# Two-layer trunk of modulated feed-forward and recurrent pooling mixer blocks

A Trainium2 kernel in raw Bass, and a series of changes to it. Each change is traced through the code, then its result is given.

The kernel streams weights in 78 units per layer through three slots: the sync queue loads `raw`, the scalar engine writes the rounded high part `w_hi`, and the vector engine writes the remainder `w_lo`. The tensor engine multiplies both parts with split activations and accumulates in eight PSUM banks. Each layer runs an up and a down phase, a mixer with pooling windows and a linear recurrence, and a second up and down phase; a normalisation follows each of the three blocks, and the GpSimd queue rescales `x` beside each but the last of the kernel. The order between engines rests on counting semaphores: `w_landed`, `hi_split`, `lo_split` and `units_done` carry a unit through its slot, and `ready(eng, g)` means that `lo_split` has reached `g + 1`.

## The inputs

The reference program's inputs, by name, type and shape:

~~~text
x_prompt: float32 [1, 256, 1024]
x_sample: float32 [8, 1, 1024]
state_pool: float32 [2, 8, 15, 512]
state_conv: float32 [2, 8, 3, 512]
state_rglru: float32 [2, 8, 512]
c_prompt: float32 [1, 1024]
c_sample: float32 [8, 1024]
w_ada: float32 [2, 1024, 9216]
b_ada: float32 [2, 9216]
ffn1_wgu: float32 [2, 1024, 5376]
ffn1_wdown: float32 [2, 2688, 1024]
w_in: float32 [2, 1024, 1536]
w_out: float32 [2, 1024, 1024]
w_pool: float32 [2, 4, 128, 128]
pool_scale: float32 [2, 512]
conv_w: float32 [2, 4, 512]
conv_b: float32 [2, 512]
w_rg_a: float32 [2, 8, 64, 64]
b_rg_a: float32 [2, 512]
w_rg_x: float32 [2, 8, 64, 64]
b_rg_x: float32 [2, 512]
lru_lambda: float32 [2, 512]
ffn2_wgu: float32 [2, 1024, 5376]
ffn2_wdown: float32 [2, 2688, 1024]
ln_g: float32 [2, 3, 1024]
ln_b: float32 [2, 3, 1024]
~~~

## The kernel

This version passes the check below. Parts that the changes do not touch are left out, as marked.

~~~python
from contextlib import ExitStack
import concourse.bass as bass
from concourse import mybir
from concourse.alu_op_type import AluOpType as ALU
ACT = mybir.ActivationFunctionType
F32 = mybir.dt.float32
F32R = mybir.dt.float32r
AX_X = mybir.AxisListType.X
P = 128
SLOTS = 3
ADA_SLOTS = 4
WINDOWS = (2, 4, 8, 16)
class Own:
    def __init__(self, eng, sem):
        self.eng, self.sem, self.n = eng, sem, 0
    def did(self, ins):
        ins.then_inc(self.sem, 1)
        self.n += 1
    def wait(self):
        self.eng.wait_ge(self.sem, self.n)
    def then(self, ins):
        self.did(ins)
        self.wait()
def trunk(nc: bass.Bass, x_prompt, x_sample, state_pool, state_conv, state_rglru, c_prompt, c_sample,
          w_ada, b_ada, ffn1_wgu, ffn1_wdown, w_in, w_out, w_pool, pool_scale, conv_w, conv_b,
          w_rg_a, b_rg_a, w_rg_x, b_rg_x, lru_lambda, ffn2_wgu, ffn2_wdown, ln_g, ln_b,
          y_prompt, y_sample, pool_prompt, conv_prompt, h_prompt, pool_sample, conv_sample, h_sample):
    DEPTH, D, _ = w_in.shape
    TP = x_prompt.shape[1]
    B = x_sample.shape[0]
    T = TP + B
    DT = D // P
    FT = ffn1_wdown.shape[1] // P
    WT = pool_scale.shape[1] // P
    BUF = state_pool.shape[2]
    CW = conv_w.shape[1]
    NMOD = w_ada.shape[2] // D
    HD = w_rg_a.shape[2]
    C = 1 + B
    ALPHA = (2 * DEPTH) ** 0.25
    EPS = 1e-5 / ALPHA ** 2
    LRU_C = 8.0
    assert (DEPTH, TP, B, DT, FT, WT, CW, HD, BUF) == (2, 256, 8, 8, 21, 4, 4, 64, 15)
    UP_UNITS, DOWN_UNITS, IN_UNITS, OUT_UNITS = FT, 12, 6, 6
    UNITS = 2 * (UP_UNITS + DOWN_UNITS) + IN_UNITS + OUT_UNITS
    UP = (0, UP_UNITS + DOWN_UNITS + IN_UNITS + OUT_UNITS)
    DOWN = (UP[0] + UP_UNITS, UP[1] + UP_UNITS)
    IN = DOWN[0] + DOWN_UNITS
    OUT = IN + IN_UNITS
    ALL_UNITS = DEPTH * UNITS
    OUT_PLAN = [(0, 2, 0), (2, 3, 0), (5, 3, 0), (0, 2, 1), (2, 3, 1), (5, 3, 1)]
    def width(g):
        u = g % UNITS
        if OUT <= u < UP[1]:
            return 4 * OUT_PLAN[u - OUT][1] * P
        if DOWN[0] <= u < IN or u >= DOWN[1]:
            return 14 * P
        return 16 * P
    S1, SC1, G1, S2, SC2, G2, S3, SC3, G3 = range(NMOD)
    CHUNKS = 4
    HALVES = 2
    VECTORS = DEPTH * NMOD
    AFTER = {2: 9, 3: 15, 4: 20, 5: 26, 9: 57, 10: 65, 12: 85, 13: 93, 14: 101}
    FIRST_HALF = {AFTER[a]: a for a in AFTER}
    LOAD_BEHIND = {2: (4, 4), 3: (15, 16), 4: (21, 22), 5: (26, 27), 6: (32, 33), 7: (38, 38), 8: (45, 46),
                   9: (50, 51), 10: (63, 64), 11: (71, 72), 12: (82, 83), 13: (91, 92), 14: (99, 100), 15: (107, 108),
                   16: (116, 116), 17: (123, 124)}
    BEHIND = {}
    for a, units in LOAD_BEHIND.items():
        for h, u in enumerate(units):
            BEHIND.setdefault(u, []).append((a, h))
    SLICE = 2 * P
    SLICES = D // SLICE
    N_BIAS = 3
    N_ROWS = 9
    N_HEADS = 5
    STATS = 3 * DEPTH
    MODS = 3 * DT + 2
    HIGHS = 3 * (DT + 1) + 2
    with ExitStack() as ctx:
        def sb(name, shape, dt=F32, c=ctx):
            return c.enter_context(nc.sbuf_tensor(name, shape, dt))
        def sem(name):
            return ctx.enter_context(nc.semaphore(name))
        raw = sb("raw", [P, SLOTS, 16 * P])
        w_hi = sb("w_hi", [P, SLOTS, 16 * P], F32R)
        w_lo = sb("w_lo", [P, SLOTS, 16 * P], F32R)
        ada_raw = sb("ada_raw", [P, ADA_SLOTS, 2 * D])
        x = sb("x", [P, DT, T])
        z = sb("z", [P, DT, T])
        with ExitStack() as c0:
            m_hi = sb("m_hi", [P, DT, T], F32R, c0)
        sqs = sb("sqs", [P, DT, T])
        m_lo = sb("m_lo", [P, DT, T], F32R)
        with ExitStack() as c1:
            h_hi = sb("h_hi", [P, FT, T], F32R, c1)
            h_lo = sb("h_lo", [P, FT, T], F32R, c1)
# ... lines 98 to 147 left out
        small = sb("small", [P, WT, B])
        h0 = sb("h0", [P, DEPTH, WT, B])
        wp = sb("wp", [P, WT, P])
        wg = sb("wg", [P, 2, WT, P])
        bank = [ctx.enter_context(nc.psum_tensor(f"bank{i}", [P, 512], F32)) for i in range(8)]
        MEAN, VAR = 4, 5
        ROWS = 2
        GATES = ((0, 0, 4), (0, 1, 5), (1, 0, 0), (1, 1, 1), (0, 2, 2), (0, 3, 3), (1, 2, 0), (1, 3, 1))
        def bias_mod(l):
            return pT[:, l, 0:NMOD * DT].rearrange("p (v m) -> p v m", v=NMOD)
        def ln_g_of(l, i):
            return pT[:, l, (NMOD + i) * DT:(NMOD + i + 1) * DT]
        def ln_b_of(l, i):
            return pT[:, l, (NMOD + 3 + i) * DT:(NMOD + 4 + i) * DT]
        def q_of(l, i):
            return qT[:, l, WT * i:WT * (i + 1)]
        def taps_of(l):
            return qT[:, l, WT:5 * WT].rearrange("p (k m) -> p k m", k=CW)
        PSC, CB, BA, BX, LAM = 0, 5, 6, 7, 8
        c8, nc8 = sp[:, 0], sp[:, 1]
        x_landed = sem("x_landed")
        c_landed = sem("c_landed")
        param_landed = [sem(f"param_landed{l}") for l in range(DEPTH)]
        w_landed = [sem(f"w_landed{i}") for i in range(SLOTS)]
        ada_landed = [sem(f"ada_landed{i}") for i in range(ADA_SLOTS)]
        stored = sem("stored")
        rows_stored = sem("rows_stored")
        y_stored = sem("y_stored")
        consts = sem("consts")
        lo_split = sem("lo_split")
        units_done = sem("units_done")
        tile_done = sem("tile_done")
        gate_read = sem("gate_read")
        up_read = sem("up_read")
        evicted = sem("evicted")
        ada_used = sem("ada_used")
        pick_ready = sem("pick_ready")
        hi_split = sem("hi_split")
        gate_done = sem("gate_done")
        h_hi_done = sem("h_hi_done")
        h_ready = sem("h_ready")
        scaled = sem("scaled")
        m_hi_done = sem("m_hi_done")
        m_ready = sem("m_ready")
        part_ready = sem("part_ready")
        mod_out = sem("mod_out")
        slice_part = sem("slice_part")
        slice_out = sem("slice_out")
        slice_read = sem("slice_read")
        bias_out = sem("bias_out")
        bias_landed = sem("bias_landed")
        heads_landed = sem("heads_landed")
        mod_read = sem("mod_read")
        prep_out = sem("prep_out")
        prep_read = sem("prep_read")
        first_sum = sem("first_sum")
        shift_out = sem("shift_out")
        sums_ready = sem("sums_ready")
        mean_out = sem("mean_out")
        var_out = sem("var_out")
        centred = sem("centred")
# ... lines 209 to 249 left out
        ada_view = w_ada.rearrange("l (j k p) (v d) -> l v j p k d", j=CHUNKS, p=P, v=NMOD)
        def ready(eng, g):
            eng.wait_ge(lo_split, g + 1)
        block = ctx.enter_context(nc.Block())
        @block.sync
        def _(sync):
            def load_unit(g):
                l, u, slot = g // UNITS, g % UNITS, g % SLOTS
                if g >= SLOTS:
                    ready(sync, g - SLOTS)
                if u < DOWN[0] or UP[1] <= u < DOWN[1]:
                    f = int(u >= UP[1])
                    half = raw[:, slot].rearrange("p (h k c) -> p h k c", h=2, c=P)
                    for h in range(2):
                        sync.dma_start(half[:, h], gu_view[f][l, h, u - UP[f]]).then_inc(w_landed[slot], 16)
                elif u < IN or u >= DOWN[1]:
                    f = int(u >= DOWN[1])
                    pair, third = divmod(u - DOWN[f], 3)
                    dst = raw[:, slot].rearrange("p (k c) -> p k c", c=2 * P)
                    for a, b in ((0, 4), (4, 7)):
                        sync.dma_start(dst[:, a:b], down_view[f][l, third, pair, :, a:b])\
                            .then_inc(w_landed[slot], 16)
                elif u < OUT:
                    dst = raw[:, slot].rearrange("p (k c) -> p k c", c=2 * P)
                    for k in (0, 4):
                        sync.dma_start(dst[:, k:k + 4], in_view[l, u - IN, :, k:k + 4]).then_inc(w_landed[slot], 16)
                else:
                    m, n, kh = OUT_PLAN[u - OUT]
                    dst = raw[:, slot, 0:4 * n * P].rearrange("p (k c) -> p k c", c=n * P)
                    for k in (0, 2):
                        sync.dma_start(dst[:, k:k + 2],
# ... lines 281 to 311 left out
        def _(pool):
# ... lines 313 to 340 left out
                load(l, st_rows[l][0:B * BUF, :], state_pool[l].rearrange("b t d -> (b t) d"))
                load(l, r_rows[l][0:B * (CW - 1), :], state_conv[l].rearrange("b t d -> (b t) d"))
                load(l, r_rows[l][24:24 + B, :], state_rglru[l])
            def load_heads(l):
                pool.dma_start(wp[:], w_pool[l].rearrange("g c d -> c g d")).then_inc(heads_landed, 16)
                for k, a in enumerate((w_rg_a, w_rg_x)):
                    for e in range(2):
                        heads = a[l].rearrange("(m e) i j -> e i m j", e=2)[e]
                        pool.dma_start(wg[HD * e:HD * (e + 1), k, :, HD * e:HD * (e + 1)], heads)\
                            .then_inc(heads_landed, 16)
            load_bias(0)
            ready(pool, 1)
            load_rows(0)
            load_bias(1)
            load_rows(1)
            ready(pool, 5)
            load_heads(0)
            for l in range(DEPTH):
                pool.dma_start(pool_sample[l, :, 0:BUF - 1], state_pool[l, :, 1:BUF]).then_inc(stored, 16)
                pool.dma_start(conv_sample[l, :, 0:CW - 2], state_conv[l, :, 1:CW - 1]).then_inc(stored, 16)
            def finish_x(l, i):
                n = l * 3 + i
                pool.wait_ge(rstd_ready, n + 1)
                ready(pool, l * UNITS + (IN, UP[1], UNITS)[i] + 2)
                for m in range(DT):
                    pool.wait_ge(less_mean, n * DT + m + 1)
                    pool.tensor_tensor(x[:, m], z[:, m], rstd[:], ALU.mult).then_inc(x_scaled, 1)
                    pool.wait_ge(x_scaled, n * DT + m + 1)
                    pool.tensor_scalar(x[:, m], x[:, m], ln_g_of(l, i)[:, m:m + 1], ln_b_of(l, i)[:, m:m + 1],
                                       ALU.mult, ALU.add).then_inc(x_ready, 1)
            for l in range(DEPTH):
                finish_x(l, 0)
                if l + 1 < DEPTH:
                    pool.wait_ge(gate_mm, 2 * WT)
                    pool.wait_ge(pool_mm, WT)
                    load_heads(l + 1)
                finish_x(l, 1)
                pool.wait_ge(rows_ready, l + 1)
                a = BUF + B
                for dst, lo, hi in ((pool_prompt[l, 0], 32 - a, 32 - B), (pool_sample[l, :, BUF - 1], 32 - B, 32),
                                    (conv_prompt[l, 0], 64 - B - (CW - 1), 64 - B),
                                    (conv_sample[l, :, CW - 2], 64 - B, 64),
                                    (h_prompt[l], 96 - B - 1, 96 - B), (h_sample[l], 96 - B, 96)):
                    pool.dma_start(dst, s_rows[lo:hi, :]).then_inc(rows_stored, 16)
                if l + 1 < DEPTH:
                    finish_x(l, 2)
            pool.wait_ge(stored, DEPTH * 2 * 16)
            pool.wait_ge(rows_stored, DEPTH * 6 * 16)
        N_CONSTS = 7 + WT + sum(w - 1 for w in WINDOWS)
        @block.tensor
        def _(pe):
            def transpose_rows(out, rows):
                return pe.transpose(out, rows, ident[0:rows.shape[0], 0:rows.shape[0]])
            pe.wait_ge(consts, N_CONSTS)
            pe.wait_ge(c_silu, 1)
            for m in range(DT):
                t = transpose_rows(bank[0][:, m * C:(m + 1) * C], c_rows[:, m * P:(m + 1) * P])
            t.then_inc(init_out, 1)
            pe.wait_ge(x_landed, 32)
            for m in range(DT):
                b = bank[1 + m % 4]
                if m >= 4:
                    if m % 2:
                        pe.wait_ge(init_read_act, (m - 3) // 2)
                    else:
                        pe.wait_ge(init_read, (m - 4) // 2 + 2)
                for a in range(TP // P):
# ... lines 408 to 418 left out
            def weight(slot, i):
                return w_hi[:, slot, i * P:(i + 1) * P], w_lo[:, slot, i * P:(i + 1) * P]
            def stat(out, w, src, start, stop):
                return pe.matmul(out[:, 0:T], w[:], src, start=start, stop=stop)
# ... lines 423 to 466 left out
            def products(l, f, k):
                g0 = l * UNITS + UP[f]
                pe.wait_ge(m_ready, l * MODS + f * (DT + 2 + DT) + k + 1)
                for j in range(2):
                    product(bank[2 * j][:, 0:T], *weight((g0 + j) % SLOTS, k), m_hi[:, k], m_lo[:, k],
                            k == 0, k == DT - 1, gate_done)
                    product(bank[2 * j + 1][:, 0:T], *weight((g0 + j) % SLOTS, DT + k), m_hi[:, k], m_lo[:, k],
                            k == 0, k == DT - 1, units_done)
            def slices(q):
# ... lines 476 to 492 left out
            def first_units():
                slices(0)
                pe.wait_ge(init_read, 1 + DT // 2)
                pe.wait_ge(init_read_act, DT // 2)
                ready(pe, 0)
                for q in range(1, SLICES):
                    slices(q)
                    if q == 1:
                        ready(pe, 1)
                    products(0, 0, 2 * q - 2)
                    products(0, 0, 2 * q - 1)
                products(0, 0, DT - 2)
                products(0, 0, DT - 1)
            def up_phase(l, f, vector):
                g0 = l * UNITS + UP[f]
                if l == 0 and f == 0:
                    first_units()
                else:
                    ready(pe, g0 + 1)
                    for k in range(DT):
                        products(l, f, k)
                if vector is not None:
                    vector_turn(vector)
                for n in range(2, UP_UNITS):
                    g, turn = g0 + n, (2 * l + f) * FT + n
                    b = 2 * (n % 3)
                    ready(pe, g)
                    if n >= 3:
                        pe.wait_ge(gate_read, turn - 2)
                    for k in range(DT):
                        product(bank[b][:, 0:T], *weight(g % SLOTS, k), m_hi[:, k], m_lo[:, k],
                                k == 0, k == DT - 1, gate_done)
                    if n >= 3:
                        pe.wait_ge(up_read, turn - 2)
                    for k in range(DT):
                        product(bank[b + 1][:, 0:T], *weight(g % SLOTS, DT + k), m_hi[:, k], m_lo[:, k],
                                k == 0, k == DT - 1, units_done)
                    if l == 0 and f == 0 and n in (5, 7):
                        pe.wait_ge(param_landed[n // 7], N_ROWS * 16)
                        if n == 5:
                            pe.wait_ge(slice_read, 2 * SLICES)
                        else:
                            pe.wait_ge(prep_read, 2)
                            pe.wait_ge(bias_landed, DEPTH * N_BIAS * 16)
                        prepare(n // 7, bank[6], bank[7])
                    beside(g)
            def down_phase(l, f):
                n = l * 3 + 2 * f
                h0_turn = (2 * l + f) * FT
                for pair in range(4):
                    for third in range(3):
                        g = l * UNITS + DOWN[f] + 3 * pair + third
                        ready(pe, g)
                        pe.wait_ge(h_ready, h0_turn + 7 * (third + 1))
                        if third == 0:
                            if pair < 2:
                                pe.wait_ge(up_read, h0_turn + FT - 2 + pair)
                            else:
                                pe.wait_ge(evicted, n * DT + 2 * (pair - 1))
                        for i in range(2):
                            if pair == 3 and third == 2 and i == 1:
                                pe.wait_ge(sums_ready, 2 * l + f + 1)
                                stat(bank[MEAN], mean_w, zsum[:], True, False)
                                stat(bank[VAR], mean_w, sqs[:, 0], True, False)
                            for k in range(7):
                                mm = product(bank[2 * (pair % 2) + i][:, 0:T], *weight(g % SLOTS, 2 * k + i),
                                             h_hi[:, 7 * third + k], h_lo[:, 7 * third + k],
                                             third == 0 and k == 0, third == 2 and k == 6)
                            if pair == 3 and third == 2 and i == 0:
                                mm.then_inc(tile_done, 1)
                        mm.then_inc(units_done, 1)
                        if pair == 2 and third == 0:
                            pe.wait_ge(first_sum, 2 * l + f + 1)
                            stat(bank[MEAN], shift_w, zsum[:], True, True).then_inc(shift_out, 1)
                        beside(g)
# ... lines 568 to 599 left out
            def mixer(l, vector):
                g0 = l * UNITS + IN
                ready(pe, g0)
                ready(pe, g0 + 1)
                for k in range(DT):
                    pe.wait_ge(m_ready, l * MODS + DT + k + 1)
                    for u in range(2):
                        for i in range(2):
                            mm = product(bank[2 * u + i][:, 0:T], *weight((g0 + u) % SLOTS, 2 * k + i),
                                         m_hi[:, k], m_lo[:, k], k == 0, k == DT - 1,
                                         units_done if i else None)
                vector_turn(vector)
                for u in range(2, IN_UNITS):
                    if u == 5:
                        pe.wait_ge(gates_read, l * 2 + 1)
                        pe.wait_ge(heads_landed, (l + 1) * N_HEADS * 16)
                        for i, (kind, m, b) in enumerate(GATES):
                            if i in (0, 4):
                                pe.wait_ge(xc_ready, l * 2 + i // 4 + 1)
                            if i >= 6:
                                pe.wait_ge(sig_done, l * (2 * WT) + i - 3)
                            pe.matmul(bank[b][:, 0:T], wg[:, kind, m, :], xc[:, m, :],
                                      start=True, stop=True).then_inc(gate_mm, 1)
                        pe.wait_ge(sig_done, l * (2 * WT) + 2)
                    ready(pe, g0 + u)
                    if u in (3, 4):
                        pe.wait_ge(up_copied, l * 2 + (u - 2))
                    for i in range(2):
                        for k in range(DT):
                            mm = product(bank[2 * (u % 3) + i][:, 0:T], *weight((g0 + u) % SLOTS, 2 * k + i),
                                         m_hi[:, k], m_lo[:, k], k == 0, k == DT - 1)
                    mm.then_inc(units_done, 1)
                pe.wait_ge(pooled_ready, l + 1)
                pe.wait_ge(sig_done, (l + 1) * (2 * WT))
                for g in range(WT):
                    pe.matmul(bank[g][:, 0:T], wp[:, g, :], z[:, g, :], start=True, stop=True)\
                      .then_inc(pool_mm, 1)
                gap = vector + 1
                vector_whole(gap)
                g0 = l * UNITS + OUT
                pe.wait_ge(ypool_done, l * WT + WT)
                pe.wait_ge(gates_read, l * 2 + 2)
                for i, (m0, w, kh) in enumerate(OUT_PLAN):
                    ready(pe, g0 + i)
                    if i == 1:
                        vector_turn(gap)
                    if i == 2:
                        pe.wait_ge(mod_read, gap - 1)
                    if i % 3 == 0:
                        pe.wait_ge(m_ready, l * MODS + 2 * DT + kh + 1)
                    for m in range(w):
                        for k in range(4):
                            mm = product(bank[m0 + m][:, 0:T], *weight((g0 + i) % SLOTS, k * w + m),
                                         m_hi[:, 4 * kh + k], m_lo[:, 4 * kh + k],
                                         kh == 0 and k == 0, kh == 1 and k == 3)
                        if kh and m < w - 1:
                            mm.then_inc(tile_done, 1)
                    mm.then_inc(units_done, 1)
# ... lines 658 to 681 left out
        def _(act):
# ... lines 683 to 688 left out
            def split(g):
                if g >= ALL_UNITS:
                    return
                n = width(g)
                act.wait_ge(w_landed[g % SLOTS], (g // SLOTS + 1) * 32)
                if g >= SLOTS:
                    act.wait_ge(units_done, g - 2)
                act.activation(w_hi[:, g % SLOTS, 0:n], raw[:, g % SLOTS, 0:n], ACT.Copy).then_inc(hi_split, 1)
            def vector_copy(a):
                act.wait_ge(ada_used, (a + 1) * CHUNKS)
                act.activation(part[:], bank[6 + a % 2][:, 0:SLICE], ACT.Copy).then_inc(part_ready, 1)
            def beside(g):
                if g - 1 in FIRST_HALF:
                    vector_copy(FIRST_HALF[g - 1])
            def square(out, src, ready, count):
                act.wait_ge(ready, count)
                act.activation(out, src, ACT.Square).then_inc(squared, 1)
            def deviation(n):
# ... lines 707 to 731 left out
            def up_phase(l, f):
                for n in range(UP_UNITS):
                    g, turn = l * UNITS + UP[f] + n, (2 * l + f) * FT + n
                    if n:
                        split(g + 2)
                    beside(g - 1)
                    act.wait_ge(gate_done, turn + 1)
                    act.activation(gate_act[:], bank[2 * (n % 3)][:, 0:T], ACT.Silu).then_inc(gate_read, 1)
                    act.wait_ge(up_read, turn + 1)
                    act.activation(h_hi[:, n], h_full[:], ACT.Copy).then_inc(h_hi_done, 1)
            def down_phase(l, f):
                k, tiles = (2 * l + f) * 2, (l * 3 + 2 * f) * DT
                for i in range(DOWN_UNITS):
                    g = l * UNITS + DOWN[f] + i
                    split(g + 2)
                    beside(g - 1)
                    if i == 1 and f == 0:
                        act.wait_ge(lam_ready, l + 1)
                        act.activation(sp[:, 4], sp[:, 3], ACT.Exp).then_inc(lam_exp, 1)
                    if i == 8:
                        square(sqs[:, 0:2], z[:, 0:2], centred, k + 1)
                        square(sqs[:, 2:4], z[:, 2:4], centred, k + 2)
                    if i == 9:
                        square(sqs[:, 4:6], z[:, 4:6], evicted, tiles + 6)
                act.activation(spare[:], eps[:], ACT.Sqrt)
                square(sqs[:, 6], z[:, 6], evicted, tiles + 7)
                square(sqs[:, 7], z[:, 7], evicted, tiles + 8)
                mean_square(l * 3 + 2 * f)
                deviation(l * 3 + 2 * f)
# ... lines 761 to 861 left out
        def _(dve):
# ... lines 863 to 872 left out
            def split(g):
                if g >= ALL_UNITS:
                    return
                n = width(g)
                dve.wait_ge(hi_split, g + 1)
                dve.tensor_tensor(w_lo[:, g % SLOTS, 0:n], raw[:, g % SLOTS, 0:n],
                                  w_hi[:, g % SLOTS, 0:n].bitcast(F32), ALU.subtract).then_inc(lo_split, 1)
            def finish_vector(a):
                l, v = a // NMOD, a % NMOD
# ... lines 882 to 935 left out
            def wide(a, n):
                return a.unsqueeze(1).broadcast_to([P, n, T])
            def subtract_mean(a):
                t = slice(a, a + 2)
                dve.tensor_tensor(z[:, t, 0:TP], z[:, t, 0:TP],
                                  bank[MEAN][:, 0:TP].unsqueeze(1).broadcast_to([P, 2, TP]), ALU.subtract)\
                   .then_inc(less_mean, 2)
            def normalise(l, i, late):
                n = l * 3 + i
                ln, lm = (l, i + 1) if i < 2 else (l + 1, 0)
                first = highs(ln, lm)
                dve.wait_ge(std_ready, n + 1)
                dve.reciprocal(rstd[:], rstd[:]).then_inc(rstd_ready, 1)
                dve.wait_ge(rstd_ready, n + 1)
                def full(m):
                    dve.scalar_tensor_tensor(sq[:, m, 0:TP], z[:, m, 0:TP], coef[:, 0, m, 0:1], rstd[:, 0:TP],
                                             ALU.mult, ALU.mult).then_inc(scaled, 1)
                def low(m):
                    dve.wait_ge(m_hi_done, first + (m + 2 if m else 1))
                    return dve.scalar_tensor_tensor(m_lo[:, m, 0:TP], sq[:, m, 0:TP], coef[:, 1, m, 0:1],
                                                    m_hi[:, m, 0:TP].bitcast(F32), ALU.add, ALU.subtract)
                samples = sq[:, :, TP:T]
                full(0)
                own.then(dve.tensor_tensor(samples, z[:, :, TP:T], rstd[:, TP:T].unsqueeze(1).broadcast_to([P, DT, B]),
                                           ALU.mult))
                own.then(dve.tensor_tensor(samples, samples, coef[:, 0, :, 1:C], ALU.mult))
                dve.tensor_tensor(samples, samples, coef[:, 1, :, 1:C], ALU.add).then_inc(sample_full, 1)
                dve.wait_ge(sample_full, n + 1 + SLICES)
                own.did(low(0))
                dve.wait_ge(m_hi_done, first + 2)
                dve.tensor_tensor(m_lo[:, :, TP:T], samples, m_hi[:, :, TP:T].bitcast(F32), ALU.subtract)\
                   .then_inc(m_ready, 1)
                full(1)
                for m in range(2, DT):
                    if m in late:
                        subtract_mean(m)
                        dve.wait_ge(less_mean, n * DT + m + 2)
                    full(m)
                    low(m - 1).then_inc(m_ready, 1)
                low(DT - 1).then_inc(m_ready, 1)
# ... lines 976 to 1018 left out
            def up_phase(l, f):
                for n in range(UP_UNITS):
                    g, turn = l * UNITS + UP[f] + n, (2 * l + f) * FT + n
                    if n:
                        split(g + 2)
                    beside(g - 1)
                    if (l or f) and n == 3:
                        finish_vector(l * NMOD + (G1, G3)[f])
                    if (l, f, n) == (0, 0, 3):
                        dve.tensor_copy(pick[:], ident[:].rearrange("p (g c) -> p g c", g=4)[:, :, 0:C])\
                            .then_inc(pick_ready, 1)
                    if (l, f) == (0, 0) and n in (6, 8):
                        take_parameters(n // 8, bank[7])
                        take_states(n // 8, bank[6], bank[7])
                    dve.wait_ge(units_done, g + 1)
                    dve.wait_ge(gate_read, turn + 1)
                    dve.wait_ge(h_ready, turn)
                    dve.tensor_tensor(h_full[:], gate_act[:], bank[2 * (n % 3) + 1][:, 0:T], ALU.mult)\
                       .then_inc(up_read, 1)
                    dve.wait_ge(h_hi_done, turn + 1)
                    dve.tensor_tensor(h_lo[:, n], h_full[:], h_hi[:, n].bitcast(F32), ALU.subtract)\
                       .then_inc(h_ready, 1)
            def down_phase(l, f):
                gate, k, n, s = (G1, G3)[f], 2 * l + f, l * 3 + 2 * f, l * 14 + f * 9
                nxt = (l, 1) if f == 0 else (l + 1, 0)
                for i in range(DOWN_UNITS):
                    g = l * UNITS + DOWN[f] + i
                    split(g + 2)
                    beside(g - 1)
                    if i == 0 and f == 0:
                        negative_lambda(l)
                    if i == 3 and f == 0:
                        softplus(l)
                    if i == 2:
                        dve.wait_ge(units_done, g + 1)
                        if l or f:
                            dve.wait_ge(x_ready, n * DT)
                        residual([(0, 0), (1, 1)], gate, x, evicted)
                        dve.wait_ge(evicted, n * DT + 2)
                        own.did(dve.tensor_tensor(zsum[:], z[:, 0], z[:, 1], ALU.add))
                    if i == 5:
                        dve.wait_ge(units_done, g + 1)
                        residual([(2, 2), (3, 3)], gate, x, evicted)
                        dve.wait_ge(evicted, n * DT + 4)
                        own.then(dve.tensor_tensor(zsum[:], zsum[:], z[:, 2], ALU.add))
                        dve.tensor_tensor(zsum[:], zsum[:], z[:, 3], ALU.add).then_inc(first_sum, 1)
                    if i == 7:
                        dve.wait_ge(shift_out, k + 1)
                        shift = wide(bank[MEAN][:, 0:T], 2)
                        for a in (0, 2):
                            dve.tensor_tensor(z[:, a:a + 2], z[:, a:a + 2], shift, ALU.subtract).then_inc(centred, 1)
                        for a in (4, 6):
                            own.did(dve.tensor_tensor(z[:, a:a + 2], x[:, a:a + 2], shift, ALU.subtract))
                    if i == 8:
                        dve.wait_ge(units_done, g + 1)
                        residual([(4, 0), (5, 1)], gate, z, evicted)
                        dve.wait_ge(evicted, n * DT + 6)
                        own.did(dve.tensor_tensor(zsum[:], z[:, 4], z[:, 5], ALU.add))
                    if i == 9 and (f == 0 or l + 1 < DEPTH):
                        coefficients(*nxt)
                    if i == 10:
                        dve.wait_ge(squared, s + 3)
                        for a in (2, 4):
                            own.then(dve.tensor_tensor(sqs[:, 0:2], sqs[:, 0:2], sqs[:, a:a + 2], ALU.add))
                        dve.tensor_tensor(sqs[:, 0], sqs[:, 0], sqs[:, 1], ALU.add).then_inc(sums_ready, 1)
                dve.wait_ge(tile_done, l * 7 + f * 6 + 1)
                residual([(6, 2)], gate, z, evicted)
                dve.wait_ge(units_done, l * UNITS + DOWN[f] + DOWN_UNITS)
                residual([(7, 3)], gate, z, evicted)
            def variance(l, i):
                n = l * 3 + i
                dve.wait_ge(mean_squared, n // 3 * 2 + n % 3 // 2 + 1)
                dve.wait_ge(var_out, n + 1)
                dve.tensor_tensor(rstd[:], bank[VAR][:, 0:T], h_full[:], ALU.subtract).then_inc(var_ready, 1)
                own.did(dve.tensor_tensor(z[:, :, TP:T], z[:, :, TP:T],
                                          bank[MEAN][:, TP:T].unsqueeze(1).broadcast_to([P, DT, B]), ALU.subtract))
                subtract_mean(0)
                dve.wait_ge(less_mean, n * DT + 2)
            def mixer(l, vector):
# ... lines 1098 to 1130 left out
                def windows():
# ... lines 1132 to 1134 left out
                    for g, w in enumerate(WINDOWS):
                        sums = (win_a, win_b)[g % 2][:, g, BUF:BUF + TP]
                        own.did(dve.scalar_tensor_tensor(z[:, g, 0:TP], sums, 1.0 / w, up[:, g, BUF:BUF + TP],
                                                         ALU.mult, ALU.subtract))
                    own.wait()
                    for g, w in enumerate(WINDOWS):
# ... lines 1141 to 1144 left out
                    own.did(dve.tensor_tensor(z[:, 0:WT, 0:16], z[:, 0:WT, 0:16], up[:, :, BUF:BUF + 16],
                                              ALU.subtract))
                    for g, w in enumerate(WINDOWS):
                        o = dve.scalar_tensor_tensor(z[:, g, TP:T], small[:, g], 1.0 / w, us[:, l, g, :, BUF],
                                                     ALU.mult, ALU.subtract)
                        if g < WT - 1:
                            own.did(o)
                    o.then_inc(pooled_ready, 1)
                g0 = l * UNITS + IN
                for i in range(4):
                    if i:
# ... lines 1156 to 1169 left out
                windows()
                g0 = l * UNITS + OUT
                split(g0)
                first = highs(l, 3)
# ... lines 1174 to 1178 left out
                own.did(dve.tensor_tensor(hs[:, :, TP:T], av[:, :, TP:T], h0[:, l], ALU.mult))
                dve.wait_ge(m_hi_done, first + 1)
                dve.tensor_tensor(m_lo[:, 0:WT], z[:, 0:WT], m_hi[:, 0:WT].bitcast(F32), ALU.subtract)\
                   .then_inc(m_ready, 1)
                split(g0 + 1)
                dve.wait_ge(root_done, l + 1)
                own.then(dve.tensor_tensor(ig[:], ig[:], rg[:], ALU.mult))
                for m in range(WT):
                    own.did(dve.tensor_tensor_scan(hs[:, m, 0:TP], av[:, m, 0:TP], ig[:, m, 0:TP], 0.0,
                                                   ALU.mult, ALU.add))
                own.then(dve.tensor_tensor(hs[:, :, TP:T], hs[:, :, TP:T], ig[:, :, TP:T], ALU.add))
                own.wait()
                finish_vector(vector + 1)
                split(g0 + 2)
                dve.wait_ge(gelu_done, l + 1)
                dve.tensor_tensor(z[:, WT:], z[:, WT:], hs[:], ALU.mult).then_inc(ylru_done, 1)
                split(g0 + 3)
                dve.wait_ge(m_hi_done, first + 2)
                dve.tensor_tensor(m_lo[:, WT:], z[:, WT:], m_hi[:, WT:].bitcast(F32), ALU.subtract)\
                   .then_inc(m_ready, 1)
                split(g0 + 4)
                split(g0 + 5)
                tiles_done = l * 7 + 1
                dve.wait_ge(tile_done, tiles_done + 1)
                residual([(0, 0)], G2, x, evicted)
                dve.wait_ge(units_done, g0 + 4)
                residual([(1, 1)], G2, x, evicted)
                n = l * 3 + 1
                dve.wait_ge(evicted, n * DT + 2)
                own.did(dve.tensor_tensor(zsum[:], z[:, 0], z[:, 1], ALU.add))
                split(g0 + 6)
                for m in (2, 3, 4, 5, 6, 7):
                    if m in (4, 7):
                        dve.wait_ge(units_done, g0 + (5 if m == 4 else 6))
                    else:
                        tiles_done += 1
                        dve.wait_ge(tile_done, tiles_done + 1)
                    residual([(m, m)], G2, x, evicted)
                    if m < 5:
                        dve.wait_ge(evicted, n * DT + m + 1)
                        own.wait()
                        own.did(dve.tensor_tensor(zsum[:], zsum[:], z[:, m], ALU.add))
                dve.wait_ge(mean_out, n + 1)
                dve.wait_ge(evicted, (n + 1) * DT)
                for a in range(0, DT, 2):
                    dve.tensor_tensor(z[:, a:a + 2], z[:, a:a + 2], wide(bank[MEAN][:, 0:T], 2), ALU.subtract)\
                       .then_inc(less_mean, 2)
                coefficients(l, 2)
                split(g0 + 7)
                dve.wait_ge(less_mean, (n + 1) * DT)
            dve.wait_ge(bias_out, 1)
            take_bias(0, bank[5][:, 0:120])
            own.wait()
            slice_input(0)
            split(0)
            slice_low(0)
            slice_input(1)
            split(1)
            slice_low(1)
            for q in range(2, SLICES):
                slice_input(q)
                slice_low(q)
            split(2)
            up_phase(0, 0)
            for l in range(DEPTH):
                down_phase(l, 0)
                variance(l, 0)
                normalise(l, 0, (2, 4, 6))
                split(l * UNITS + IN + 2)
                mixer(l, l * NMOD + S3)
                normalise(l, 1, ())
                split(l * UNITS + UP[1] + 2)
                up_phase(l, 1)
                down_phase(l, 1)
                variance(l, 2)
                if l + 1 < DEPTH:
                    normalise(l, 2, (2, 4, 6))
                    split((l + 1) * UNITS + 2)
                    up_phase(l + 1, 0)
            n = STATS - 1
            dve.wait_ge(std_ready, n + 1)
            dve.reciprocal(rstd[:], rstd[:]).then_inc(rstd_ready, 1)
            dve.wait_ge(rstd_ready, n + 1)
            for m in range(DT):
                if m in (2, 4, 6):
                    subtract_mean(m)
                    dve.wait_ge(less_mean, n * DT + m + 2)
                dve.scalar_tensor_tensor(x[:, m], z[:, m], ln_g_of(1, 2)[:, m:m + 1], rstd[:], ALU.mult, ALU.mult)\
                   .then_inc(scaled, 1)
            for j in range(2):
                dve.wait_ge(fin_out, 2 * j + 2)
                dve.tensor_copy(x_rows[:, :, 2 * j * P:(2 * j + 2) * P].rearrange("p a (i d) -> p i a d", i=2),
                                bank[j][:].rearrange("p (i a d) -> p i a d", i=2, a=2)).then_inc(fin_read, 1)
            for j in range(2):
                dve.wait_ge(fin_out, 4 * j + 4)
                dve.tensor_copy(ys_rows[:, 4 * j * P:(4 * j + 4) * P], bank[6 + j][0:B, :]).then_inc(fin_read, 1)
_INS = ['x_prompt', 'x_sample', 'state_pool', 'state_conv', 'state_rglru', 'c_prompt', 'c_sample', 'w_ada', 'b_ada',
        'ffn1_wgu', 'ffn1_wdown', 'w_in', 'w_out', 'w_pool', 'pool_scale', 'conv_w', 'conv_b', 'w_rg_a', 'b_rg_a',
        'w_rg_x', 'b_rg_x', 'lru_lambda', 'ffn2_wgu', 'ffn2_wdown', 'ln_g', 'ln_b']
def kernel(**inputs):
    import numpy as _np
    import concourse.bacc as _bacc
    from concourse import mybir as _mybir
    from concourse.bass_utils import run_bass_kernel_spmd as _run
    depth, decs, buf, width = inputs['state_pool'].shape
    cw1 = inputs['state_conv'].shape[2]
    outs = [tuple(inputs['x_prompt'].shape), tuple(inputs['x_sample'].shape), (depth, 1, buf, width),
            (depth, 1, cw1, width), (depth, 1, width), (depth, decs, buf, width), (depth, decs, cw1, width),
            (depth, decs, width)]
    nc = _bacc.Bacc("TRN2", target_bir_lowering=False, num_devices=1)
    arrays, args = {}, []
    for name in _INS:
        a = _np.ascontiguousarray(inputs[name])
        arrays[f"in_{name}_dram"] = a
        args.append(nc.dram_tensor(f"in_{name}_dram", a.shape, _mybir.dt.from_np(a.dtype), kind="ExternalInput").ap())
    for i, shape in enumerate(outs):
        args.append(nc.dram_tensor(f"out_{i}_dram", shape, _mybir.dt.float32, kind="ExternalOutput").ap())
# ... lines 1296 to 1299 left out
~~~

## The check

Each version is built for the chip and then run in the instruction-level simulator with its race detector on. The run must end, and the outputs must be finite and agree with the reference within bounds. A version can fail by a data race (a PSUM bank conflict among them), a semaphore race, a deadlock, NaN or inf, wrong values, a read of memory that it has not written, or a refusal by the build. The simulator fills memory that was never written with NaN and refuses most reads of bytes that still belong to an earlier tile.

## Change 1, to the kernel above

~~~diff
--- before.py
+++ after.py
@@ -368,12 +368,20 @@
                     pool.wait_ge(x_scaled, n * DT + m + 1)
                     pool.tensor_scalar(x[:, m], x[:, m], ln_g_of(l, i)[:, m:m + 1], ln_b_of(l, i)[:, m:m + 1],
                                        ALU.mult, ALU.add).then_inc(x_ready, 1)
+            def low_part(g):
+                n = width(g)
+                pool.wait_ge(hi_split, g + 1)
+                ready(pool, g - 1)
+                pool.tensor_tensor(w_lo[:, g % SLOTS, 0:n], raw[:, g % SLOTS, 0:n],
+                                   w_hi[:, g % SLOTS, 0:n].bitcast(F32), ALU.subtract).then_inc(lo_split, 1)
             for l in range(DEPTH):
                 finish_x(l, 0)
                 if l + 1 < DEPTH:
                     pool.wait_ge(gate_mm, 2 * WT)
                     pool.wait_ge(pool_mm, WT)
                     load_heads(l + 1)
+                for g in (l * UNITS + UP[1], l * UNITS + UP[1] + 1):
+                    low_part(g)
                 finish_x(l, 1)
                 pool.wait_ge(rows_ready, l + 1)
                 a = BUF + B
@@ -1206,7 +1214,6 @@
                 n = l * 3 + 1
                 dve.wait_ge(evicted, n * DT + 2)
                 own.did(dve.tensor_tensor(zsum[:], z[:, 0], z[:, 1], ALU.add))
-                split(g0 + 6)
                 for m in (2, 3, 4, 5, 6, 7):
                     if m in (4, 7):
                         dve.wait_ge(units_done, g0 + (5 if m == 4 else 6))
@@ -1224,7 +1231,6 @@
                     dve.tensor_tensor(z[:, a:a + 2], z[:, a:a + 2], wide(bank[MEAN][:, 0:T], 2), ALU.subtract)\
                        .then_inc(less_mean, 2)
                 coefficients(l, 2)
-                split(g0 + 7)
                 dve.wait_ge(less_mean, (n + 1) * DT)
             dve.wait_ge(bias_out, 1)
             take_bias(0, bank[5][:, 0:120])
@@ -1247,6 +1253,7 @@
                 split(l * UNITS + IN + 2)
                 mixer(l, l * NMOD + S3)
                 normalise(l, 1, ())
+                ready(dve, l * UNITS + UP[1] + 1)
                 split(l * UNITS + UP[1] + 2)
                 up_phase(l, 1)
                 down_phase(l, 1)
~~~

The change moves the `w_lo` subtraction for units `UP[1]` and `UP[1] + 1` of each layer from the vector engine's `mixer` to a new `low_part` on the GpSimd queue, and adds a `ready` wait before the vector engine's next `split`. Two things are to be checked: whether `lo_split` still rises in unit order across both engines, and whether the GpSimd queue reaches `low_part` without a circular wait.

`UP[1]` is 45, so in layer 0 `low_part` handles units 45 and 46. `low_part(45)` passes `ready(pool, 44)` when `lo_split` is 45, the count left by the vector engine's `split(g0 + 5)`. Its own increment makes 46, which `low_part(46)` awaits, and `ready(dve, l * UNITS + UP[1] + 1)` awaits 47 before unit 47 is split. Each writer starts on its predecessor's count, so the order 44, 45, 46, 47 holds. Slot 0 is free for unit 45, because `hi_split` >= 46 follows the scalar engine's wait for `units_done` >= 43, the end of unit 42. Layer 1 adds 78 to every count.

Ahead of `low_part` stand `finish_x(l, 0)` and, in layer 0, `gate_mm` >= 8 and `pool_mm` >= 4, which the tensor engine's `mixer` raises before its `OUT` units. `hi_split` 46 and 47 need `units_done` 43 and 44, whose low parts come from `split(g0 + 3)` and `split(g0 + 4)`, ahead of the added vector wait. `finish_x(l, 1)`, which needs `lo_split` >= 48, stands behind `low_part`. No circle forms.

Verdict: it passes the check.

Result: the version passed the check.

## Change 2, to the kernel above

~~~diff
--- before.py
+++ after.py
@@ -10,6 +10,7 @@
 SLOTS = 3
 ADA_SLOTS = 4
 WINDOWS = (2, 4, 8, 16)
+LOG_AND_EXP = 6
 class Own:
     def __init__(self, eng, sem):
         self.eng, self.sem, self.n = eng, sem, 0
@@ -62,9 +63,9 @@
     VECTORS = DEPTH * NMOD
     AFTER = {2: 9, 3: 15, 4: 20, 5: 26, 9: 57, 10: 65, 12: 85, 13: 93, 14: 101}
     FIRST_HALF = {AFTER[a]: a for a in AFTER}
-    LOAD_BEHIND = {2: (4, 4), 3: (15, 16), 4: (21, 22), 5: (26, 27), 6: (32, 33), 7: (38, 38), 8: (45, 46),
+    LOAD_BEHIND = {2: (4, 4), 3: (15, 16), 4: (21, 22), 5: (26, 27), 6: (32, 33), 7: (38, 38), 8: (46, 46),
                    9: (50, 51), 10: (63, 64), 11: (71, 72), 12: (82, 83), 13: (91, 92), 14: (99, 100), 15: (107, 108),
-                   16: (116, 116), 17: (123, 124)}
+                   16: (116, 116), 17: (124, 124)}
     BEHIND = {}
     for a, units in LOAD_BEHIND.items():
         for h, u in enumerate(units):
@@ -175,6 +176,7 @@
         y_stored = sem("y_stored")
         consts = sem("consts")
         lo_split = sem("lo_split")
+        half_split = sem("half_split")
         units_done = sem("units_done")
         tile_done = sem("tile_done")
         gate_read = sem("gate_read")
~~~

The change adds an unused constant `LOG_AND_EXP` and an unused semaphore `half_split`, and moves the first-half loads of vectors 8 and 17 in `LOAD_BEHIND` one unit later. Two things are to be checked: whether both halves of those vectors still land in `ada_raw` under the counts their readers await, and whether the added semaphore leaves the kernel within the number the core has.

`BEHIND` is filled by `append((a, h))`. The entries around vector 8 ran (7, 0) and (7, 1) at 38, (8, 0) at 45, (8, 1) at 46, (9, 0) at 50; now (8, 0) and (8, 1) share 46. No entry is added, dropped or overtaken, and the diff alters no wait or increment. Vectors 2, 7 and 16 already keep both halves behind one unit. The one new dependence is (8, 0) on unit 46, where (8, 1) already stood.

Loading unit 46 needs `ready(sync, 43)`, which the vector `mixer` meets with `split(g0 + 4)`; `finish_vector` for `l * NMOD + G3`, vector 8, comes later in that program, in `up_phase(0, 1)` at `n == 3`. `AFTER` has no key 8 or 17, so neither first half is scheduled alone there. For vector 17 the unit is 124 = 78 + 46. The awaited counts are still reached.

The printed declarations from `x_landed` to `centred` make 47 semaphores, and the printed code uses 29 further names, such as `x_ready` and `gate_mm`. With `half_split` that is 77; the Trainium skill's architecture page gives a NeuronCore 256. The lines left out may name more, and some of the 256 on the core are reserved, but the addition likely fits.

Verdict: it passes the check.

Result: the version passed the check.

## Change 3, on top of change 1

~~~diff
--- before.py
+++ after.py
@@ -380,8 +380,6 @@
                     pool.wait_ge(gate_mm, 2 * WT)
                     pool.wait_ge(pool_mm, WT)
                     load_heads(l + 1)
-                for g in (l * UNITS + UP[1], l * UNITS + UP[1] + 1):
-                    low_part(g)
                 finish_x(l, 1)
                 pool.wait_ge(rows_ready, l + 1)
                 a = BUF + B
@@ -1214,6 +1212,7 @@
                 n = l * 3 + 1
                 dve.wait_ge(evicted, n * DT + 2)
                 own.did(dve.tensor_tensor(zsum[:], z[:, 0], z[:, 1], ALU.add))
+                split(g0 + 6)
                 for m in (2, 3, 4, 5, 6, 7):
                     if m in (4, 7):
                         dve.wait_ge(units_done, g0 + (5 if m == 4 else 6))
@@ -1231,6 +1230,7 @@
                     dve.tensor_tensor(z[:, a:a + 2], z[:, a:a + 2], wide(bank[MEAN][:, 0:T], 2), ALU.subtract)\
                        .then_inc(less_mean, 2)
                 coefficients(l, 2)
+                split(g0 + 7)
                 dve.wait_ge(less_mean, (n + 1) * DT)
             dve.wait_ge(bias_out, 1)
             take_bias(0, bank[5][:, 0:120])
@@ -1253,7 +1253,6 @@
                 split(l * UNITS + IN + 2)
                 mixer(l, l * NMOD + S3)
                 normalise(l, 1, ())
-                ready(dve, l * UNITS + UP[1] + 1)
                 split(l * UNITS + UP[1] + 2)
                 up_phase(l, 1)
                 down_phase(l, 1)
~~~

The change puts `split(g0 + 6)` and `split(g0 + 7)` back in the vector engine's `mixer`, and removes the GpSimd calls of `low_part` and the vector engine's added `ready` wait, leaving `low_part` defined. Two things are to be checked: whether every unit's `w_lo` is written and counted in `lo_split` exactly once, and whether vector program order alone keeps the later `split` calls in unit order.

In the vector engine's `mixer`, `g0` is `l * UNITS + OUT`, which is 39 in layer 0, so `split(g0 + 6)` and `split(g0 + 7)` are units 45 and 46. They follow `split(g0 + 5)`, which leaves `lo_split` at 45, and make it 46 and 47. The two calls of `low_part` for the same units are deleted, so its definition issues no instruction. Units 45 and 46 are each written once and counted once; layer 1 does the same for 123 and 124.

After `normalise(l, 1, ())` comes `split(l * UNITS + UP[1] + 2)`, unit 47, and `up_phase(l, 1)` goes on with `split(g + 2)` from `n` = 1, unit 48. All of these sit on the vector queue, which the Trainium skill's page on the tensor engine calls strict FIFO, so 45, 46, 47, 48 are counted in that order without the deleted `ready`.

The restored waits can be met. Unit 45's high part needs `units_done` >= 43, which `dve.wait_ge(units_done, g0 + 4)` has already seen, and unit 46's needs 44, after the wait for `g0 + 6` = 45 at `m` = 7.

Verdict: it passes the check.

Result: the version passed the check.

## Change 4, to the kernel above

~~~diff
--- before.py
+++ after.py
@@ -1247,6 +1247,7 @@
                 split(l * UNITS + IN + 2)
                 mixer(l, l * NMOD + S3)
                 normalise(l, 1, ())
+                ready(dve, l * UNITS + UP[1] + 1)
                 split(l * UNITS + UP[1] + 2)
                 up_phase(l, 1)
                 down_phase(l, 1)
~~~

The change makes the vector engine wait, after `normalise(l, 1, ())`, until `lo_split` covers unit `UP[1] + 1` of the layer, before it calls `split` for the next unit. Two things are to be checked: whether every `lo_split` increment that the wait needs is issued ahead of it, and whether the `hi_split` counts behind those increments can arrive without vector work that follows the wait.

In layer 0 the added line asks for `lo_split` >= 47, because `UP[1] + 1` is 46. The vector engine's own `mixer`, called just before `normalise(l, 1, ())`, issues `split(g0 + 6)` and `split(g0 + 7)` with `g0` = 39. These are units 45 and 46, and their increments take the count from 45 to 47. In layer 1 the wait is for 125, and the same two calls handle units 123 and 124. Every increment that the wait needs is therefore issued ahead of it on the same queue.

Each `split` stands behind `dve.wait_ge(hi_split, g + 1)`, so the vector engine has met `hi_split` 46 and 47 before it reaches the added line. On the scalar engine those counts need `units_done` 43 and 44. Before `split(g0 + 6)` the vector engine passes `dve.wait_ge(units_done, g0 + 4)`, which is 43, and before `split(g0 + 7)` it passes the wait for `g0 + 6`, which is 45. Their loads need `ready(sync, 42)` and `ready(sync, 43)`, supplied by `split(g0 + 3)` and `split(g0 + 4)`. No vector work behind the wait feeds it; the two subtractions only have to finish.

Verdict: it passes the check.

Result: the version passed the check.
